# A change to a kernel

A Trainium2 kernel in raw Bass. Each change is traced through the code before it is run; then its result is given, and at the end why.

## The inputs

From the reference program:

~~~python
D_MODEL = 1024
BATCH = 1
SEQ = 256
DEPTH = 2
DEC_BATCH = 1
DEC_SEQ = 64
PAST_LEN = 256
CHUNK = 64
Q_BLOCK = 128
PLE_DIM = 256
EPS = 1e-6
A_HEADS = 8
A_DH = 64
A_DV = 2 * A_DH
A_QK = A_HEADS * 2 * A_DH
A_WIDTH = A_HEADS * A_DV
ROPE_DIM = A_DH // 4
ROPE_THETA = 500000.0
G_HEADS = 4
G_DK = D_MODEL // 2 // G_HEADS
G_DV = D_MODEL // G_HEADS
G_KW = G_HEADS * G_DK
G_VW = G_HEADS * G_DV
G_RANK = 16
G_NORMALIZER = 16.0
SUB = 16
D_FF = ((8 * D_MODEL // 3 + 255) // 256) * 256
IN_SPLITS = (A_QK, A_QK, A_WIDTH, G_KW, G_KW, G_VW, G_VW, G_RANK, D_MODEL, D_MODEL)
IN_WIDTH = A_QK + A_QK + A_WIDTH + G_KW + G_KW + G_VW + G_VW + G_RANK + D_MODEL + D_MODEL
kernel_name = 'chunk_stream_diffattn_gla_hybrid'
~~~

The reference program's inputs, by name, type and shape:

~~~text
x_prompt: float32 [1, 256, 1024]
x_sample: float32 [1, 64, 1024]
p_prompt: float32 [2, 1, 256, 256]
p_sample: float32 [2, 1, 64, 256]
cache_k: float32 [2, 1, 256, 8, 128]
cache_v: float32 [2, 1, 256, 8, 128]
state_gla: float32 [2, 1, 4, 128, 256]
w_in: float32 [2, 1024, 8208]
norm_mix: float32 [2, 1024]
lambda_q1: float32 [2, 64]
lambda_k1: float32 [2, 64]
lambda_q2: float32 [2, 64]
lambda_k2: float32 [2, 64]
a_subln: float32 [2, 128]
w_pa: float32 [2, 1024, 1024]
w_ga2: float32 [2, 16, 512]
b_ga: float32 [2, 512]
g_norm: float32 [2, 256]
w_pb: float32 [2, 1024, 1024]
w_o: float32 [2, 1024, 1024]
norm_ffn: float32 [2, 1024]
w_f1: float32 [2, 1024, 2816]
w_f3: float32 [2, 1024, 2816]
w_f2: float32 [2, 2816, 1024]
norm_ple: float32 [2, 1024]
w_ple: float32 [2, 256, 1024]
w_ple_gate: float32 [2, 1024, 1024]
final_norm: float32 [1024]
~~~

## The kernel

This version passes the check below. Parts that the changes do not touch are left out, as marked.

~~~python
from contextlib import ExitStack
import concourse.bass as bass
from concourse import mybir
F32 = mybir.dt.float32
F32R = mybir.dt.float32r
ALU = mybir.AluOpType
ACT = mybir.ActivationFunctionType
AX = mybir.AxisListType
P = 128
DEPTH = 2
D = 1024
KC = D // P
TP, TS = 256, 64
T = TP + TS
PAST = 256
HEADS, DH, DV = 8, 64, 128
GH, GDK, GDV, RANK = 4, 128, 256, 16
CH = 64
NCH = T // CH
FF = 2816
FC = FF // P
PLE = 256
EPS = 1e-6
LEVELS = [32, 16, 8, 4, 2, 1]
NL = len(LEVELS)
UW = 256
C_Q, C_K, C_V = 0, 1024, 2048
C_QG, C_KG, C_VG, C_RG = 3072, 3584, 4096, 5120
C_AG, C_GA, C_GB = 6144, 6160, 7184
IN_W = 8208
MIX_IT, MIX_N = 4, 16
MRG_IT, MRG_N = 4, 4
OUT_IT, OUT_N = 2, 4
FUP_IT, FUP_N = 11, 4
FDN_IT, FDN_N = 2, 12
PLE_IT, PLE_N = 2, 4
# ... lines 37 to 41 left out
TILES = PLE_0 + PLE_IT * PLE_N
RES_MRG = MRG_0
RES_FUP = RES_MRG + MRG_IT * MRG_N
RESULTS = RES_FUP + FUP_IT * FUP_N
FDN_K = [8, 8, 6]
CREDIT_TILE = 4
CREDIT_RES = 2
K_ID, K_ONE, K_COS, K_SIN, K_RST = 0, 128, 256, 576, 896
K_MASK = 1216
K_ID2 = K_MASK + (NL + 1) * CH
K_MQ = K_ID2 + 64
K_EPS = K_MQ + 128
K_A5 = K_EPS + 1
K_B5 = K_A5 + 5
K_LI = K_B5 + 5
K_GS = K_LI + DEPTH
R_MIX, R_FFN, R_PLE, R_FIN, R_SUB, R_GN, R_BG = 0, 16, 32, 48, 56, 58, 62
NPAR = 70
NCONST = K_GS + NPAR
U_MIX, U_FFN, U_PLE, U_SUB, U_GN, U_BG, U_C5 = 0, 8, 16, 24, 25, 27, 31
NCUR = 36
SWAP = [8 + i for i in range(8)] + list(range(8)) + list(range(16, 32))
def wait_plain(eng, known, sem, value):
    value = eng.to_reg(value)
    eng.wait_ge(known, 16)
    eng.wait_ge(sem, value)
SIGMOID, LN_EXP, SILU = 2, 6, 18
class Steps:
    def __init__(self, eng, sem, base, total):
        self.eng, self.sem, self.base, self.total, self.n = eng, sem, base, total, 0
    def put(self, ins):
        self.n += 1
        ins.then_inc(self.sem, 1)
    def wait(self):
        self.eng.wait_ge(self.sem, self.base + self.n)
    def close(self):
        assert self.n == self.total, (self.n, self.total)
def encoder(nc, A, O):
# ... lines 80 to 103 left out
    def sb(name, shape, dt=F32, where=ctx):
        return where.enter_context(nc.sbuf_tensor(name, shape, dt))
    def sem(name):
        return ctx.enter_context(nc.semaphore(name))
    xT = sb("xT", [P, KC, T])
    x_hi = sb("x_hi", [P, KC, T], F32R)
    x_lo = sb("x_lo", [P, KC, T], F32R)
# ... lines 111 to 113 left out
    cst = sb("cst", [P, NCONST])
    parT = sb("parT", [P, NPAR])
    c5 = sb("c5", [P, DEPTH, 5])
    cur = sb("cur", [P, NCUR])
# ... lines 118 to 124 left out
    with ExitStack() as where:
# ... lines 126 to 128 left out
        E = sb("E", [P, NL + 2, T], where=where)
# ... lines 130 to 132 left out
        kdT = sb("kdT", [P, 3, P], where=where)
# ... lines 134 to 157 left out
        S = sb("S", [P, 4, GDV], where=where)
        S_smp = sb("S_smp", [P, GDV], where=where)
        gab = sb("gab", [P, 2 * KC, T], where=where)
        oag = sb("oag", [P, 2 * KC, T], where=where)
    o_sb, zr, og_t, sig, og_q = vz, vgT, z, rot, qr
    mix_hi, mix_lo = oag[:, 0:KC, :].bitcast(F32R), oag[:, KC:2 * KC, :].bitcast(F32R)
# ... lines 164 to 189 left out
    big = [ctx.enter_context(nc.psum_tensor(f"big{i}", [P, 512], F32)) for i in range(2)]
    X = [ctx.enter_context(nc.psum_tensor(f"X{i}", [P, 512], F32)) for i in range(6)]
    raw_in = [sem("raw_in0"), sem("raw_in1")]
    consts_in = sem("consts_in")
    par_in = sem("par_in")
    x_in = sem("x_in")
    lam_in = sem("lam_in")
    ag_in = sem("ag_in")
# ... lines 198 to 210 left out
    result_read = sem("result_read")
    x_ready = sem("x_ready")
# ... lines 213 to 215 left out
    xhi_ready = sem("xhi_ready")
    xlo_ready = sem("xlo_ready")
    cur_ready = sem("cur_ready")
# ... lines 219 to 227 left out
    gla_qk_ready = sem("gla_qk_ready")
# ... lines 229 to 243 left out
    k_trans = sem("k_trans")
    k_copied = sem("k_copied")
    v_trans = sem("v_trans")
    v_copied = sem("v_copied")
    scores_done = sem("scores_done")
# ... lines 249 to 258 left out
    gates_ready = sem("gates_ready")
# ... lines 260 to 263 left out
    mixlo_ready = sem("mixlo_ready")
# ... lines 265 to 272 left out
    gz_ready = sem("gz_ready")
# ... lines 274 to 285 left out
    act_rms, act_decay, act_mix = sem("act_rms"), sem("act_decay"), sem("act_mix")
    pool_sq, pool_acc = sem("pool_sq"), sem("pool_acc")
    ident = cst[:, K_ID:K_ID + P]
# ... lines 289 to 292 left out
    def bc(ap, shape):
        return ap.broadcast_to(shape)
    def rows(tile):
        return TS if tile == 2 else P
    def halves(ap, h):
        v = ap.rearrange("p (n a h) -> p n a h", a=2, h=h)
        return v[:, :, 0, :], v[:, :, 1, :]
    block = ctx.enter_context(nc.Block())
    @block.sync
    def _(sp):
        sp.dma_start(cst[:, :], A["consts"]).then_inc(consts_in, 16)
        sp.dma_start(x_tok[:, 0:2, :], x_p).then_inc(x_in, 16)
        sp.dma_start(x_tok[0:TS, 2, :], x_s[:, :]).then_inc(x_in, 16)
        def unit(tb, c, src, row0, nrow, col0):
            sp.wait_ge(lo_ready, tb + (2 * c + CREDIT_TILE - 2))
            for r in range(0, nrow, nrow // 2):
                sp.dma_start(w_raw[:, c % 2, r:r + nrow // 2, :],
                             src[:, bass.ds(row0 + r, nrow // 2), bass.ds(col0, UW)]).then_inc(raw_in[c % 2], 16)
        def qk_unit(tb, l, j):
            sp.wait_ge(lo_ready, tb + (CREDIT_TILE - 2))
            for half, col in enumerate((C_QG, C_KG)):
                sp.dma_start(w_raw[:, 0, :, half * P:(half + 1) * P],
                             w_in[:, bass.ds(l * KC, KC), bass.ds(j * P + col, P)]).then_inc(raw_in[0], 16)
# ... lines 316 to 369 left out
    def _(pool):
        for n, key in enumerate(("lambda_q1", "lambda_k1", "lambda_q2", "lambda_k2")):
            pool.dma_start(lrow[:, n, :], A[key].rearrange("(a l) d -> a (l d)", a=1)).then_inc(lam_in, 16)
        pool.sem_inc(stores_left, 1)
        def clear_ssq(sums_seen):
            if sums_seen is not None:
                wait_plain(pool, consts_in, norm_sum, sums_seen)
            nc.gpsimd.memset(ssq[:, :], 0.0).then_inc(pool_acc, 1)
        def square(n, chunk):
            pool.wait_ge(pool_acc, n[1])
            wait_plain(pool, consts_in, x_ready, n[0] + 1)
            nc.gpsimd.tensor_tensor(sqt[:, None, :], xT[:, chunk, :], xT[:, chunk, :], ALU.mult).then_inc(pool_sq, 1)
            pool.wait_ge(pool_sq, n[0] + 1)
            nc.gpsimd.tensor_tensor(ssq[:, :], ssq[:, :], sqt[:, :], ALU.add).then_inc(pool_acc if n[2] else ssq_ready, 1)
# ... lines 384 to 386 left out
        def squares_of_loop(l, norm, iters, per):
            clear_ssq(l * 3 + norm)
            with pool.Fori(0, iters - 1) as j:
                for t in range(per):
                    n = pool.snap(l * 24 + j * per + (8 * norm + t))
                    a = pool.snap(l * 24 + j * per + (8 * norm + t + 1))
                    square((n, a, True), bass.ds(j * per + t, 1))
            for t in range(per):
                c = (iters - 1) * per + t
                n = pool.snap(l * 24 + (8 * norm + c))
                square((n, n + 1, c < KC - 1), slice(c, c + 1))
        with pool.Fori(0, DEPTH) as l:
            with pool.Fori(0, MIX_IT) as j:
                v = pool.snap(l * MIX_IT + j + 1)
                k_count, v_count = pool.snap(v * 7 - 3), pool.snap(v * 4)
                b = E[:, NL + 1, :]
                pool.wait_ge(bcur_ready, v)
                for lev, h in enumerate(LEVELS):
                    first, second = halves(b, h)
# ... lines 406 to 431 left out
    def _(act):
        def hi(tb, tb8, t, nk):
            act.wait_ge(raw_in[(t // 2) % 2], tb8 + 32 * (t // 4 + 1))
            act.wait_ge(tile_done, tb + (t + 1))
            nc.scalar.copy(w_hi[:, t % 4, 0:nk, :], w_raw[:, (t // 2) % 2, 0:nk, (t % 2) * P:(t % 2 + 1) * P]).then_inc(hi_ready, 1)
        def base(l, j, per, first):
            return act.snap(l * TILES + j * per + first), act.snap(l * (8 * TILES) + j * (8 * per) + 8 * first)
        def tables(which):
            act.add_instruction(mybir.InstLoadActFuncSet(name=nc.get_next_instruction_name(), ins=[], outs=[], act_func_set_id=which))
        def rms(out, src, scale, done, steps, arrived, count):
            act.wait_ge(arrived, count)
            steps.put(nc.scalar.activation(out, src[:, 0:T], ACT.Ln, scale=scale, bias=cst[:, K_EPS:K_EPS + 1]))
            steps.wait()
            nc.scalar.activation(out, out, ACT.Exp, scale=-0.5).then_inc(done, 1)
        def norm_input(l, s, col):
            for m in range(KC):
                if m == 0:
                    act.wait_ge(cur_ready, l + 1)
                if s or m == 0:
                    act.wait_ge(x_ready, l * 24 + (8 * s + (m + 1 if s else KC)))
                nc.scalar.activation(x_hi[:, m, :], xT[:, m, :], ACT.Copy, scale=cur[:, col + m:col + m + 1]).then_inc(xhi_ready, 1)
            steps = Steps(act, act_rms, l * 3 + s, 1)
            rms(rstd[:, :], X[0], 1.0 / D, rstd_ready, steps, norm_sum, l * 3 + (s + 1))
            steps.close()
# ... lines 456 to 459 left out
        for t in range(2):
            act.wait_ge(raw_in[0], 32)
            nc.scalar.copy(w_hi[:, t, :, :], w_raw[:, 0, :, t * P:(t + 1) * P]).then_inc(hi_ready, 1)
        act.wait_ge(lsum_ready, 1)
        nc.scalar.activation(lexp[:, :, :], lsum[:, :, :], ACT.Exp).then_inc(lexp_ready, 1)
        with act.Fori(0, DEPTH) as l:
            tables(LN_EXP)
            norm_input(l, 0, U_MIX)
            act.wait_ge(zg_ready, l + 1)
            steps = Steps(act, act_decay, l * 2, 2)
            steps.put(nc.scalar.activation(lg, zg, ACT.Abs))
# ... lines 471 to 475 left out
            with act.Fori(0, MIX_IT) as j:
                tb, tb8 = base(l, j, MIX_N, 0)
                v = act.snap(l * MIX_IT + j + 1)
                st = Steps(act, act_mix, v * 5 - 5, 5)
                def at(per, k):
                    return v * per + (k - per)
                def exps(h):
                    act.wait_ge(negmax_ready, at(2, h + 1))
                    if h:
                        act.wait_ge(att_trans, at(2, 1))
                    for n, (dst, src) in enumerate(((p0[:, 0, :], X[4][:, 2 * P:3 * P]), (p0[:, 1, :], X[5][:, 2 * P:3 * P]),
                                                    (p1[:, 0, :], X[4][:, 0:2 * P]), (p1[:, 1, :], X[5][:, 0:2 * P]),
                                                    (p_s[:, :], X[0][:, 0:PAST + TS]))):
                        nc.scalar.activation(dst, src, ACT.Exp, bias=nb[:, n:n + 1], scale=DH ** -0.5,
                                             accum_out=sums[:, n:n + 1]).then_inc(probs_ready, 1)
                def att_copy(h):
                    act.wait_ge(att_trans, at(2, h + 1))
                    if h:
                        act.wait_ge(pv_done, at(2, 1))
                    src = X[3] if h == 0 else X[4]
                    nc.scalar.copy(attT[:, P:P + 384], src[:, 0:384]).then_inc(att_copied, 1)
                    nc.scalar.copy(attT[0:TS, 512:576], src[0:TS, 384:448]).then_inc(att_copied, 1)
                    nc.scalar.copy(attT[:, 0:P], X[0][:, 0:P]).then_inc(att_copied, 1)
                def o_copy(h, src):
                    act.wait_ge(pv_done, at(2, h + 1))
                    nc.scalar.copy(o_sb[:, h, :], src[:, 0:T]).then_inc(o_squared, 1)
                    if h:
                        act.wait_ge(o_sum, at(2, 1))
                    nc.scalar.activation(o_sq[:, :], src[:, 0:T], ACT.Square).then_inc(o_squared, 1)
                def tok_copy(dst, src, h, done):
                    nc.scalar.copy(dst[:, 0:2, h * P:(h + 1) * P], src[:, 0:2 * P].rearrange("p (a b) -> p a b", a=2)).then_inc(done, 1)
                    nc.scalar.copy(dst[0:TS, 2, h * P:(h + 1) * P], src[0:TS, 2 * P:3 * P]).then_inc(done, 1)
                for t in range(MIX_N):
                    hi(tb, tb8, t + 2, KC)
                    if t == 2:
                        act.wait_ge(args_ready, v * (2 * NL + 1))
                        nc.scalar.activation(E[:, 0:NL + 1, :], E[:, 0:NL + 1, :], ACT.Exp).then_inc(decay_ready, 1)
                        nc.scalar.activation(E[:, NL + 1, :], E[:, NL + 1, :], ACT.Exp).then_inc(decay_ready, 1)
                    if t == 5:
                        act.wait_ge(stores_left, v)
                        for h in range(2):
                            act.wait_ge(k_trans, at(4, 1 + h))
                            tok_copy(k_tok, X[1 + h], h, k_copied)
                        act.wait_ge(k_trans, at(4, 3))
                        nc.scalar.copy(kcT[:, :, :], X[3][:, :].rearrange("p (a b) -> p a b", a=2)).then_inc(k_copied, 1)
                        act.wait_ge(k_trans, at(4, 4))
                        tok_copy(kdT, X[0], 0, k_copied)
                    if t == 7:
                        exps(0)
                    if t == 10:
                        for e in range(2):
# ... lines 527 to 545 left out
                    if t == 15:
                        for e in range(2):
                            act.wait_ge(og_done, at(2, e + 1))
                            nc.scalar.activation(og_q[:, e, :], X[2 + e][:, 0:T], ACT.Square).then_inc(og_squared, 1)
                        rms(rs[:, 0, :], X[1], 1.0 / DV, o_rstd, st, o_sum, at(2, 1))
                o_copy(1, X[0])
                rms(rs[:, 2, :], X[4], 1.0 / GDV, og_rstd, st, og_sum, v)
                rms(rs[:, 1, :], X[5], 1.0 / DV, o_rstd, st, o_sum, at(2, 2))
                st.close()
            for n, c in enumerate(list(range(KC, 2 * KC)) + list(range(KC))):
                if n == 0:
                    act.wait_ge(tile_done, l * TILES + (MRG_0 + CREDIT_TILE))
                if n in (0, KC - 2, KC):
                    act.wait_ge(branch_ready, l * (3 * MIX_IT) + 3 * MIX_IT - {0: 3, KC - 2: 1, KC: 0}[n])
                nc.scalar.copy((x_hi[:, c - KC, :] if c >= KC else a_hi[:, c, :]), oag[:, c, :]).then_inc(bhi_ready, 1)
            act.wait_ge(result_read, l * RESULTS + (RES_MRG + CREDIT_RES))
            for c in (KC, 0):
                nc.scalar.activation(gab[:, c:c + KC, :], gab[:, c:c + KC, :], ACT.Sigmoid).then_inc(gates_ready, 1)
            with act.Fori(0, MRG_IT) as j:
                tb, tb8 = base(l, j, MRG_N, MRG_0)
                for t in range(MRG_N):
                    hi(tb, tb8, t + 2, KC)
                wait_plain(act, consts_in, mixed_ready, l * MRG_IT + j + 1)
                nc.scalar.copy(mix_hi[:, bass.ds(j * 2, 2), :], m2[:, :, :]).then_inc(mixhi_ready, 1)
            with act.Fori(0, OUT_IT) as j:
                tb, tb8 = base(l, j, OUT_N, OUT_0)
                for t in range(OUT_N):
                    hi(tb, tb8, t + 2, KC)
            tables(LN_EXP)
            norm_input(l, 1, U_FFN)
            tables(SILU)
            with act.Fori(0, FUP_IT) as j:
                tb, tb8 = base(l, j, FUP_N, FUP_0)
# ... lines 579 to 585 left out
            for c in range(2):
                act.wait_ge(pe_trans, l * 2 + (c + 1))
                nc.scalar.copy(peT[:, c, :], X[3 + c][:, 0:T]).then_inc(peT_ready, 1)
            with act.Fori(0, FDN_IT) as j:
                tb, tb8 = base(l, j, FDN_N, FDN_0)
                for t in range(FDN_N):
                    hi(tb, tb8, t + 2, FDN_K[(t + 2) // 2 % 3])
            tables(LN_EXP)
            norm_input(l, 2, U_PLE)
            tables(SIGMOID)
            with act.Fori(0, PLE_IT) as j:
                tb, tb8 = base(l, j, PLE_N, PLE_0)
# ... lines 598 to 608 left out
    def _(dve):
# ... lines 610 to 613 left out
        tt = nc.vector.tensor_tensor
        stt = nc.vector.scalar_tensor_tensor
        def lo(tb, t, nk):
            dve.wait_ge(hi_ready, tb + (t + 1))
            tt(w_lo[:, t % 4, 0:nk, :], w_raw[:, (t // 2) % 2, 0:nk, (t % 2) * P:(t % 2 + 1) * P],
               w_hi[:, t % 4, 0:nk, :].bitcast(F32), ALU.subtract).then_inc(lo_ready, 1)
        def lo_input(l, s, col):
            for m in range(KC):
                dve.wait_ge(xhi_ready, l * 24 + (8 * s + m + 1))
                stt(x_lo[:, m, :], xT[:, m, :], cur[:, col + m:col + m + 1], x_hi[:, m, :].bitcast(F32),
                    ALU.mult, ALU.subtract).then_inc(xlo_ready, 1)
        st = Steps(dve, dve_pro, 0, 7)
        for m in range(KC):
            dve.wait_ge(x_trans, m + 1)
            nc.vector.tensor_copy(xT[:, m, :], X[m % 4][:, 0:T]).then_inc(x_ready, 1)
        dve.wait_ge(consts_in, 16)
        dve.wait_ge(par_trans, 1)
        st.put(tt(parT[:, :], X[4][:, 0:NPAR], cst[:, K_GS:K_GS + NPAR], ALU.mult))
        dve.wait_ge(lam_in, 64)
        for n in range(2):
# ... lines 634 to 649 left out
        with dve.Fori(0, DEPTH) as l:
# ... lines 651 to 654 left out
            dve.wait_ge(cur_ready, l + 1)
            dve.wait_ge(ag_in, l * 32 + 32)
            tt(w_agg[:, :, :], w_ag[:, :, :], bc(cur[:, U_MIX:U_MIX + KC, None], [P, KC, RANK]), ALU.mult).then_inc(agg_ready, 1)
            lo_input(l, 0, U_MIX)
            dve.wait_ge(ag_done, l + 1)
            dve.wait_ge(rstd_ready, l * 3 + 1)
            tt(agT[:, :], X[1][0:RANK, 0:T], rstd[0:RANK, :], ALU.mult).then_inc(agT_ready, 1)
# ... lines 662 to 678 left out
                def at(per, k):
                    return v * per + (k - per)
                def result(t):
                    dve.wait_ge(tile_done, tb + (t + 1 + CREDIT_TILE))
                def out_tile(dst, t):
                    result(t)
                    tt(dst, big[t % 2][:, 0:T], rstd[:, :], ALU.mult).then_inc(result_read, 1)
                def written(t):
                    wait_plain(dve, consts_in, result_read, rb + (t + 1 + CREDIT_RES))
                def rope(dst, n):
                    nc.vector.stream_shuffle(rot[:, :, :], z[:, :, :], SWAP).then_inc(shuffled, 1)
                    st.put(tt(dst[:, :, :], z[:, :, :], cos2, ALU.mult))
                    st.wait()
                    dve.wait_ge(sin_ready, at(2, n + 1))
                    tt(dst[:, :, :], dst[:, :, :], rot[:, :, :], ALU.add).then_inc(rope_ready, 1)
                def negmax(h):
                    dve.wait_ge(scores_done, at(2, h + 1))
                    for m in range(2):
                        nc.vector.tensor_reduce(mx[:, m:m + 1], X[4 + m][:, 2 * P:3 * P], AX.X, ALU.max)
                        nc.vector.tensor_reduce(mx[:, 2 + m:3 + m], X[4 + m][:, 0:2 * P], AX.X, ALU.max)
                    st.put(nc.vector.tensor_reduce(mx[:, 4:5], X[0][:, 0:PAST + TS], AX.X, ALU.max))
                    st.wait()
                    nc.vector.tensor_scalar(nb[:, :], mx[:, :], -DH ** -0.5, None, ALU.mult).then_inc(negmax_ready, 1)
                def difference(h):
                    dve.wait_ge(probs_ready, at(10, 5 * h + 5))
                    st.put(nc.vector.reciprocal(coef[:, :], sums[:, :]))
                    st.wait()
                    st.put(tt(coef[:, :], coef[:, :], cur[:, U_C5:U_C5 + 5], ALU.mult))
                    st.wait()
                    nc.vector.tensor_scalar(p0[:, 0, :], p0[:, 0, :], coef[:, 0:1], None, ALU.mult)
                    st.put(nc.vector.tensor_scalar(p1[:, 0, :], p1[:, 0, :], coef[:, 2:3], None, ALU.mult))
                    st.wait()
                    stt(p0[:, 0, :], p0[:, 1, :], coef[:, 1:2], p0[:, 0, :], ALU.mult, ALU.add)
                    stt(p1[:, 0, :], p1[:, 1, :], coef[:, 3:4], p1[:, 0, :], ALU.mult, ALU.add)
                    nc.vector.tensor_scalar(dmat[:, :], cst[:, K_ID2:K_ID2 + TS], coef[:, 4:5], None, ALU.mult).then_inc(maps_ready, 1)
                def state(c, dst, old, src):
                    stt(dst, old, ebl[:, c:c + 1], src, ALU.mult, ALU.add).then_inc(state_ready, 1)
                    dve.wait_ge(state_ready, at(5, {0: 1, 1: 2, 2: 3, 3: 4, 4: 5}[c]))
# ... lines 717 to 790 left out
                def head_out(h):
                    dve.wait_ge(o_rstd, at(2, h + 1))
                    stt(oag[:, bass.ds(j * 2 + h, 1), :], o_sb[:, h:h + 1, :], cur[:, U_SUB:U_SUB + 1], rs[:, h:h + 1, :],
                        ALU.mult, ALU.mult).then_inc(branch_ready, 1)
# ... lines 795 to 799 left out
                tt(oag[:, bass.ds(j * 2 + KC, 2), :], og_t[:, :, :], zr[:, :, :], ALU.mult).then_inc(branch_ready, 1)
                head_out(1)
                st.close()
            for n, c in enumerate(list(range(KC, 2 * KC)) + list(range(KC))):
                dve.wait_ge(bhi_ready, l * (2 * KC) + (n + 1))
                to, hi = (x_lo[:, c - KC, :], x_hi[:, c - KC, :]) if c >= KC else (a_lo[:, c, :], a_hi[:, c, :])
                tt(to, oag[:, c, :], hi.bitcast(F32), ALU.subtract).then_inc(blo_ready, 1)
            with dve.Fori(0, MRG_IT) as j:
                tb = dve.snap(l * TILES + j * MRG_N + MRG_0)
                rb = dve.snap(l * RESULTS + j * MRG_N + RES_MRG)
                for t in range(MRG_N):
                    lo(tb, t + 2, KC)
                    dve.wait_ge(gates_ready, l * 2 + (t // 2 + 1))
                    dve.wait_ge(tile_done, tb + (t + 1 + CREDIT_TILE))
                    c = t % 2 + (KC if t < 2 else 0)
                    tt((m1 if t < 2 else m2)[:, t % 2:t % 2 + 1, :], big[t % 2][:, None, 0:T], gab[:, bass.ds(j * 2 + c, 1), :],
# ... lines 816 to 818 left out
                dve.wait_ge(mixed_ready, l * MRG_IT + j + 1)
                dve.wait_ge(mixhi_ready, l * MRG_IT + j + 1)
                tt(mix_lo[:, bass.ds(j * 2, 2), :], m2[:, :, :], mix_hi[:, bass.ds(j * 2, 2), :].bitcast(F32), ALU.subtract).then_inc(mixlo_ready, 1)
            with dve.Fori(0, OUT_IT) as j:
                tb = dve.snap(l * TILES + j * OUT_N + OUT_0)
                for t in range(OUT_N):
                    lo(tb, t + 2, KC)
                    dve.wait_ge(tile_done, tb + (t + 1 + CREDIT_TILE))
                    x = xT[:, bass.ds(j * 4 + t, 1), :]
                    tt(x, big[t % 2][:, None, 0:T], x, ALU.add).then_inc(x_ready, 1)
            lo_input(l, 1, U_FFN)
            wait_plain(dve, consts_in, rstd_ready, l * 3 + 2)
            with dve.Fori(0, FUP_IT) as j:
                tb = dve.snap(l * TILES + j * FUP_N + FUP_0)
# ... lines 833 to 840 left out
                dve.wait_ge(h_ready, l * FUP_IT + j + 1)
                dve.wait_ge(hhi_ready, l * FUP_IT + j + 1)
                tt(h_lo[:, bass.ds(j * 2, 2), :], f3z[:, :, :], h_hi[:, bass.ds(j * 2, 2), :].bitcast(F32), ALU.subtract).then_inc(hlo_ready, 1)
            with dve.Fori(0, FDN_IT) as j:
                tb = dve.snap(l * TILES + j * FDN_N + FDN_0)
                for t in range(FDN_N):
                    lo(tb, t + 2, FDN_K[(t + 2) // 2 % 3])
                    if t // 2 % 3 == 2:
                        dve.wait_ge(tile_done, tb + (t + 1 + CREDIT_TILE))
                        x = xT[:, bass.ds(j * 4 + (t // 6 * 2 + t % 2), 1), :]
                        tt(x, big[t % 2][:, None, 0:T], x, ALU.add).then_inc(x_ready, 1)
            lo_input(l, 2, U_PLE)
            wait_plain(dve, consts_in, rstd_ready, l * 3 + 3)
            with dve.Fori(0, PLE_IT) as j:
                tb = dve.snap(l * TILES + j * PLE_N + PLE_0)
# ... lines 856 to 873 left out
    def _(pe):
        mm = nc.tensor.matmul
        pe.sem_inc(tile_done, CREDIT_TILE)
        def tile(tb, t, xh, xl, k0=0, nk=KC, start=True, stop=True, chunk_wait=None):
            pe.wait_ge(lo_ready, tb + (t + 1 + CREDIT_TILE))
            out = big[t % 2][:, 0:T]
            for k in range(nk):
                if chunk_wait is not None:
                    pe.wait_ge(chunk_wait[0], chunk_wait[1] + (k + 1))
                wh, wl = w_hi[:, t % 4, k, :], w_lo[:, t % 4, k, :]
                mm(out, wh, xh[:, k0 + k, :], start=start and k == 0, stop=False)
                mm(out, wh, xl[:, k0 + k, :], start=False, stop=False)
                last = mm(out, wl, xh[:, k0 + k, :], start=False, stop=stop and k == nk - 1)
            last.then_inc(tile_done, 1)
        def transposes(out, srcs):
            for i in range(3):
                last = nc.tensor.transpose(out[0:rows(i), i * P:(i + 1) * P], srcs[:, i * P:i * P + rows(i)], ident)
            return last
        def norm_sums(count):
            pe.wait_ge(ssq_ready, count)
            mm(X[0][:, 0:T], ones, ssq[:, :], start=True, stop=True).then_inc(norm_sum, 1)
# ... lines 895 to 904 left out
        nc.tensor.transpose(X[4][:, 0:NPAR], par[:, :], ident[0:NPAR, 0:NPAR]).then_inc(par_trans, 1)
        pe.wait_ge(lneg_ready, 1)
        mm(X[5][:, 0:DEPTH], ones[0:1, :], lneg[:, :], start=True, stop=True).then_inc(lam_bc, 1)
        with pe.Fori(0, DEPTH) as l:
            pe.wait_ge(x_ready, l * 24 + 8)
            pe.wait_ge(agg_ready, l + 1)
            for k in range(KC):
# ... lines 912 to 918 left out
            with pe.Fori(0, MIX_IT) as j:
# ... lines 920 to 923 left out
                def at(per, k):
                    return v * per + (k - per)
                def scores(h):
                    q, k, kc = qr[:, h, :], kr[:, h, :], kcT[:, h, :]
                    mq = cst[0:1, K_MQ:K_MQ + P]
                    for m in range(2):
                        r = slice(m * DH, (m + 1) * DH)
                        for at0, q0, nk in ((0, P, 2 * P), (2 * P, 0, P)):
                            last64 = X[4 + m][:, at0 + nk - CH:at0 + nk]
                            mm(X[4 + m][:, at0:at0 + nk - CH], q[r, q0:q0 + P], k[r, 0:nk - CH], start=True, stop=True)
                            mm(last64, q[r, q0:q0 + P], k[r, nk - CH:nk], start=True, stop=False)
                            mm(last64, mq, cst[0:1, K_ONE:K_ONE + CH], start=False, stop=True)
                    for m in range(2):
                        r = slice(m * DH, (m + 1) * DH)
                        mm(X[0][r, 0:PAST], q[r, TP:T], kc[r, :], start=True, stop=True)
                        last = mm(X[0][r, PAST:PAST + TS], q[r, TP:T], k[r, TP:T], start=True, stop=True)
                    last.then_inc(scores_done, 1)
                def att_transposes(h):
                    out = X[3] if h == 0 else X[4]
                    pe.wait_ge(maps_ready, at(2, h + 1))
                    for i in range(2):
                        nc.tensor.transpose(out[:, i * P:(i + 1) * P], p1[:, 0, i * P:(i + 1) * P], ident)
                    nc.tensor.transpose(X[0][:, 0:P], p0[:, 0, :], ident)
                    for i in range(3):
                        n = rows(i)
                        last = mm(out[0:n, 2 * P + i * TS:2 * P + (i + 1) * TS], p_s[:, i * P:i * P + n], dmat[:, :], start=True, stop=True)
                    last.then_inc(att_trans, 1)
                def values(h, out):
                    c = slice(h * P, (h + 1) * P)
                    pe.wait_ge(att_copied, at(6, 3 * h + 3))
                    mm(out[:, 0:P], v_tok[:, 0, c], attT[:, 0:P], start=True, stop=True)
                    mm(out[:, P:2 * P], v_tok[:, 0, c], attT[:, P:2 * P], start=True, stop=False)
                    mm(out[:, P:2 * P], v_tok[:, 1, c], attT[:, 2 * P:3 * P], start=False, stop=True)
                    mm(out[:, TP:T], v_past[:, 0, c], attT[:, 384:448], start=True, stop=False)
                    mm(out[:, TP:T], v_past[:, 1, c], attT[:, 448:512], start=False, stop=False)
                    mm(out[:, TP:T], v_tok[0:TS, 2, c], attT[0:TS, 512:576], start=False, stop=True).then_inc(pv_done, 1)
                def chunk_rows(c):
                    return slice((c % 2) * CH, (c % 2) * CH + CH)
                def own_sum(c, out):
                    return mm(out, kdT[chunk_rows(c), c // 2, :], vg_tok[chunk_rows(c), c // 2, :], start=True, stop=True)
                for t in range(MIX_N):
                    pe.wait_ge(result_read, rb + (t - 1 + CREDIT_RES))
                    tile(tb, t, x_hi, x_lo, chunk_wait=(xlo_ready, xc) if t == 0 else None)
                    if t == 5:
# ... lines 968 to 971 left out
                        for h in range(2):
                            for i in range(2):
                                last = nc.tensor.transpose(X[3][:, (2 * h + i) * P:(2 * h + i + 1) * P],
                                                           k_raw[:, i, h * P:(h + 1) * P], ident)
                        last.then_inc(k_trans, 1)
                        pe.wait_ge(gla_qk_ready, v)
                        transposes(X[0], E[:, NL, :]).then_inc(k_trans, 1)
                    if t == 6:
                        pe.wait_ge(rope_ready, 2 * v)
                        pe.wait_ge(k_copied, 7 * v)
                        scores(0)
                    if t == 7:
                        for pair in range(3):
                            for c in range(2 * pair, min(2 * pair + 2, NCH)):
                                cols = slice(c * CH, (c + 1) * CH)
# ... lines 987 to 1001 left out
                        pe.wait_ge(att_copied, at(6, 3))
                        scores(1)
                    if t == 11:
                        own_sum(0, X[3][:, 0:GDV])
                        own_sum(2, X[3][:, GDV:2 * GDV]).then_inc(u_done, 1)
                    if t == 12:
                        pe.wait_ge(v_copied, 4 * v)
# ... lines 1009 to 1042 left out
            with pe.Fori(0, MRG_IT) as j:
# ... lines 1044 to 1046 left out
                for t in range(MRG_N):
                    if t == 2:
                        pe.wait_ge(blo_ready, l * (2 * KC) + 2 * KC)
                    pe.wait_ge(result_read, rb + (t - 1 + CREDIT_RES))
                    xh, xl = (x_hi, x_lo) if t < 2 else (a_hi, a_lo)
                    tile(tb, t, xh, xl, chunk_wait=(blo_ready, bc0) if t == 0 else None)
            with pe.Fori(0, OUT_IT) as j:
                tb = pe.snap(l * TILES + j * OUT_N + OUT_0)
                for t in range(OUT_N):
                    if t == 0:
                        pe.wait_ge(mixlo_ready, l * MRG_IT + MRG_IT)
                    pe.wait_ge(x_ready, l * 24 + j * 4 + (8 + t - 1))
                    tile(tb, t, mix_hi, mix_lo)
            def up(j, first):
                tb = pe.snap(l * TILES + j * FUP_N + FUP_0)
                rb = pe.snap(l * RESULTS + j * FUP_N + RES_FUP)
                xc = pe.snap(l * 24 + 8)
                for t in range(FUP_N):
                    pe.wait_ge(result_read, rb + (t - 1 + CREDIT_RES))
                    tile(tb, t, x_hi, x_lo, chunk_wait=(xlo_ready, xc) if first and t == 0 else None)
                    if first and t == 0:
                        norm_sums(l * 3 + 2)
# ... lines 1069 to 1088 left out
            def gate(j, first):
# ... lines 1090 to 1092 left out
                for t in range(PLE_N):
# ... lines 1094 to 1096 left out
                    for c in range(2):
                        last = mm(X[1 + t % 2][:, 0:T], wple[:, t // 2, c, t % 2 * P:(t % 2 + 1) * P], peT[:, c, :],
                                  start=c == 0, stop=c == 1)
                    last.then_inc(ple_done, 1)
                    pe.wait_ge(gz_ready, n8 + (t + 1))
                    tile(tb, t, x_hi, x_lo, chunk_wait=(xlo_ready, xc) if first and t == 0 else None)
                    if first and t == 0:
                        norm_sums(l * 3 + 3)
# ... lines 1105 to 1115 left out
OUTS = [("y_prompt", (1, TP, D)), ("y_sample", (1, TS, D)),
# ... lines 1117 to 1154 left out
def kernel(**inputs):
# ... lines 1156 to 1159 left out
    arrays, A, O = {}, {}, {}
    for name, a in list(inputs.items()) + [("consts", constants())]:
        a = np.ascontiguousarray(a)
        arrays[f"in_{name}"] = a
        A[name] = nc.dram_tensor(f"in_{name}", a.shape, F32, kind="ExternalInput").ap()
    for name, shape in OUTS:
        O[name] = nc.dram_tensor(f"out_{name}", shape, F32, kind="ExternalOutput").ap()
# ... lines 1167 to 1170 left out
~~~

## The check

Each version is built for the chip and then run in the instruction-level simulator with its race detector on. The run must end, and the outputs must be finite and agree with the reference within bounds. A version can fail by a data race, a semaphore race, a deadlock, NaN or inf, wrong values, a read of memory that it has not written, or a refusal by the build. The simulator fills memory that was never written with NaN and refuses most reads of bytes that still belong to an earlier tile.

## Change 1, to the kernel above

~~~diff
--- before.py
+++ after.py
@@ -191,6 +191,7 @@
     X = [ctx.enter_context(nc.psum_tensor(f"X{i}", [P, 512], F32)) for i in range(6)]
     raw_in = [sem("raw_in0"), sem("raw_in1")]
     consts_in = sem("consts_in")
+    tables_in = sem("tables_in")
     par_in = sem("par_in")
     x_in = sem("x_in")
     lam_in = sem("lam_in")
@@ -300,9 +301,10 @@
     block = ctx.enter_context(nc.Block())
     @block.sync
     def _(sp):
-        sp.dma_start(cst[:, :], A["consts"]).then_inc(consts_in, 16)
+        sp.dma_start(cst[:, 0:K_COS], A["consts"][:, 0:K_COS]).then_inc(consts_in, 16)
         sp.dma_start(x_tok[:, 0:2, :], x_p).then_inc(x_in, 16)
         sp.dma_start(x_tok[0:TS, 2, :], x_s[:, :]).then_inc(x_in, 16)
+        sp.dma_start(cst[:, K_COS:NCONST], A["consts"][:, K_COS:NCONST]).then_inc(tables_in, 16)
         def unit(tb, c, src, row0, nrow, col0):
             sp.wait_ge(lo_ready, tb + (2 * c + CREDIT_TILE - 2))
             for r in range(0, nrow, nrow // 2):
@@ -371,6 +373,7 @@
         for n, key in enumerate(("lambda_q1", "lambda_k1", "lambda_q2", "lambda_k2")):
             pool.dma_start(lrow[:, n, :], A[key].rearrange("(a l) d -> a (l d)", a=1)).then_inc(lam_in, 16)
         pool.sem_inc(stores_left, 1)
+        pool.wait_ge(tables_in, 16)
         def clear_ssq(sums_seen):
             if sums_seen is not None:
                 wait_plain(pool, consts_in, norm_sum, sums_seen)
@@ -443,13 +446,9 @@
             steps.put(nc.scalar.activation(out, src[:, 0:T], ACT.Ln, scale=scale, bias=cst[:, K_EPS:K_EPS + 1]))
             steps.wait()
             nc.scalar.activation(out, out, ACT.Exp, scale=-0.5).then_inc(done, 1)
-        def norm_input(l, s, col):
-            for m in range(KC):
-                if m == 0:
-                    act.wait_ge(cur_ready, l + 1)
-                if s or m == 0:
-                    act.wait_ge(x_ready, l * 24 + (8 * s + (m + 1 if s else KC)))
-                nc.scalar.activation(x_hi[:, m, :], xT[:, m, :], ACT.Copy, scale=cur[:, col + m:col + m + 1]).then_inc(xhi_ready, 1)
+        def norm_chunk(l, s, m, col):
+            nc.scalar.activation(x_hi[:, m, :], xT[:, m, :], ACT.Copy, scale=cur[:, col + m:col + m + 1]).then_inc(xhi_ready, 1)
+        def norm_rstd(l, s):
             steps = Steps(act, act_rms, l * 3 + s, 1)
             rms(rstd[:, :], X[0], 1.0 / D, rstd_ready, steps, norm_sum, l * 3 + (s + 1))
             steps.close()
@@ -460,11 +459,17 @@
         for t in range(2):
             act.wait_ge(raw_in[0], 32)
             nc.scalar.copy(w_hi[:, t, :, :], w_raw[:, 0, :, t * P:(t + 1) * P]).then_inc(hi_ready, 1)
+        act.wait_ge(consts_in, 16)
+        act.wait_ge(tables_in, 16)
         act.wait_ge(lsum_ready, 1)
         nc.scalar.activation(lexp[:, :, :], lsum[:, :, :], ACT.Exp).then_inc(lexp_ready, 1)
         with act.Fori(0, DEPTH) as l:
             tables(LN_EXP)
-            norm_input(l, 0, U_MIX)
+            act.wait_ge(cur_ready, l + 1)
+            act.wait_ge(x_ready, l * 24 + KC)
+            for m in range(KC):
+                norm_chunk(l, 0, m, U_MIX)
+            norm_rstd(l, 0)
             act.wait_ge(zg_ready, l + 1)
             steps = Steps(act, act_decay, l * 2, 2)
             steps.put(nc.scalar.activation(lg, zg, ACT.Abs))
@@ -476,7 +481,7 @@
             with act.Fori(0, MIX_IT) as j:
                 tb, tb8 = base(l, j, MIX_N, 0)
                 v = act.snap(l * MIX_IT + j + 1)
-                st = Steps(act, act_mix, v * 5 - 5, 5)
+                st = Steps(act, act_mix, v * 9 - 9, 9)
                 def at(per, k):
                     return v * per + (k - per)
                 def exps(h):
@@ -505,6 +510,15 @@
                 def tok_copy(dst, src, h, done):
                     nc.scalar.copy(dst[:, 0:2, h * P:(h + 1) * P], src[:, 0:2 * P].rearrange("p (a b) -> p a b", a=2)).then_inc(done, 1)
                     nc.scalar.copy(dst[0:TS, 2, h * P:(h + 1) * P], src[0:TS, 2 * P:3 * P]).then_inc(done, 1)
+                def sigmoid(x, first):
+                    for n in range(3):
+                        if n:
+                            wait_plain(act, consts_in, act_mix, v * 9 + (first + n - 9))
+                        ins = nc.scalar.activation(x, x, ACT.Ln if n == 1 else ACT.Exp, scale=1.0 if n == 1 else -1.0,
+                                                   bias=cst[:, K_ONE:K_ONE + 1] if n == 1 else 0.0)
+                        if n < 2:
+                            st.put(ins)
+                    return ins
                 for t in range(MIX_N):
                     hi(tb, tb8, t + 2, KC)
                     if t == 2:
@@ -518,9 +532,9 @@
                             tok_copy(k_tok, X[1 + h], h, k_copied)
                         act.wait_ge(k_trans, at(4, 3))
                         nc.scalar.copy(kcT[:, :, :], X[3][:, :].rearrange("p (a b) -> p a b", a=2)).then_inc(k_copied, 1)
+                    if t == 7:
                         act.wait_ge(k_trans, at(4, 4))
-                        tok_copy(kdT, X[0], 0, k_copied)
-                    if t == 7:
+                        tok_copy(kdT, X[3], 0, k_copied)
                         exps(0)
                     if t == 10:
                         for e in range(2):
@@ -547,10 +561,14 @@
                         for e in range(2):
                             act.wait_ge(og_done, at(2, e + 1))
                             nc.scalar.activation(og_q[:, e, :], X[2 + e][:, 0:T], ACT.Square).then_inc(og_squared, 1)
+                        wait_plain(act, consts_in, result_read, l * RESULTS + j * MIX_N + (14 + CREDIT_RES))
+                        sigmoid(gab[:, bass.ds(j * 2, 2), :], 2).then_inc(gates_ready, 1)
                         rms(rs[:, 0, :], X[1], 1.0 / DV, o_rstd, st, o_sum, at(2, 1))
                 o_copy(1, X[0])
                 rms(rs[:, 2, :], X[4], 1.0 / GDV, og_rstd, st, og_sum, v)
                 rms(rs[:, 1, :], X[5], 1.0 / DV, o_rstd, st, o_sum, at(2, 2))
+                wait_plain(act, consts_in, result_read, l * RESULTS + j * MIX_N + (16 + CREDIT_RES))
+                sigmoid(gab[:, bass.ds(j * 2 + KC, 2), :], 7).then_inc(gates_ready, 1)
                 st.close()
             for n, c in enumerate(list(range(KC, 2 * KC)) + list(range(KC))):
                 if n == 0:
@@ -558,21 +576,22 @@
                 if n in (0, KC - 2, KC):
                     act.wait_ge(branch_ready, l * (3 * MIX_IT) + 3 * MIX_IT - {0: 3, KC - 2: 1, KC: 0}[n])
                 nc.scalar.copy((x_hi[:, c - KC, :] if c >= KC else a_hi[:, c, :]), oag[:, c, :]).then_inc(bhi_ready, 1)
-            act.wait_ge(result_read, l * RESULTS + (RES_MRG + CREDIT_RES))
-            for c in (KC, 0):
-                nc.scalar.activation(gab[:, c:c + KC, :], gab[:, c:c + KC, :], ACT.Sigmoid).then_inc(gates_ready, 1)
             with act.Fori(0, MRG_IT) as j:
                 tb, tb8 = base(l, j, MRG_N, MRG_0)
                 for t in range(MRG_N):
                     hi(tb, tb8, t + 2, KC)
                 wait_plain(act, consts_in, mixed_ready, l * MRG_IT + j + 1)
                 nc.scalar.copy(mix_hi[:, bass.ds(j * 2, 2), :], m2[:, :, :]).then_inc(mixhi_ready, 1)
-            with act.Fori(0, OUT_IT) as j:
+            for j in range(OUT_IT):
                 tb, tb8 = base(l, j, OUT_N, OUT_0)
                 for t in range(OUT_N):
                     hi(tb, tb8, t + 2, KC)
-            tables(LN_EXP)
-            norm_input(l, 1, U_FFN)
+                    if m := j * OUT_N + t:
+                        act.wait_ge(x_ready, l * 24 + (8 + m))
+                        norm_chunk(l, 1, m - 1, U_FFN)
+            act.wait_ge(x_ready, l * 24 + (8 + KC))
+            norm_chunk(l, 1, KC - 1, U_FFN)
+            norm_rstd(l, 1)
             tables(SILU)
             with act.Fori(0, FUP_IT) as j:
                 tb, tb8 = base(l, j, FUP_N, FUP_0)
@@ -586,12 +605,18 @@
             for c in range(2):
                 act.wait_ge(pe_trans, l * 2 + (c + 1))
                 nc.scalar.copy(peT[:, c, :], X[3 + c][:, 0:T]).then_inc(peT_ready, 1)
-            with act.Fori(0, FDN_IT) as j:
+            for j in range(FDN_IT):
                 tb, tb8 = base(l, j, FDN_N, FDN_0)
                 for t in range(FDN_N):
                     hi(tb, tb8, t + 2, FDN_K[(t + 2) // 2 % 3])
+                    m = j * 4 + t // 6 * 2 + t % 2
+                    if t // 2 % 3 == 2 and m:
+                        act.wait_ge(x_ready, l * 24 + (16 + m))
+                        norm_chunk(l, 2, m - 1, U_PLE)
             tables(LN_EXP)
-            norm_input(l, 2, U_PLE)
+            act.wait_ge(x_ready, l * 24 + (16 + KC))
+            norm_chunk(l, 2, KC - 1, U_PLE)
+            norm_rstd(l, 2)
             tables(SIGMOID)
             with act.Fori(0, PLE_IT) as j:
                 tb, tb8 = base(l, j, PLE_N, PLE_0)
@@ -617,16 +642,16 @@
             dve.wait_ge(hi_ready, tb + (t + 1))
             tt(w_lo[:, t % 4, 0:nk, :], w_raw[:, (t // 2) % 2, 0:nk, (t % 2) * P:(t % 2 + 1) * P],
                w_hi[:, t % 4, 0:nk, :].bitcast(F32), ALU.subtract).then_inc(lo_ready, 1)
-        def lo_input(l, s, col):
-            for m in range(KC):
-                dve.wait_ge(xhi_ready, l * 24 + (8 * s + m + 1))
-                stt(x_lo[:, m, :], xT[:, m, :], cur[:, col + m:col + m + 1], x_hi[:, m, :].bitcast(F32),
-                    ALU.mult, ALU.subtract).then_inc(xlo_ready, 1)
+        def lo_chunk(l, s, m, col):
+            dve.wait_ge(xhi_ready, l * 24 + (8 * s + m + 1))
+            stt(x_lo[:, m, :], xT[:, m, :], cur[:, col + m:col + m + 1], x_hi[:, m, :].bitcast(F32),
+                ALU.mult, ALU.subtract).then_inc(xlo_ready, 1)
         st = Steps(dve, dve_pro, 0, 7)
         for m in range(KC):
             dve.wait_ge(x_trans, m + 1)
             nc.vector.tensor_copy(xT[:, m, :], X[m % 4][:, 0:T]).then_inc(x_ready, 1)
         dve.wait_ge(consts_in, 16)
+        dve.wait_ge(tables_in, 16)
         dve.wait_ge(par_trans, 1)
         st.put(tt(parT[:, :], X[4][:, 0:NPAR], cst[:, K_GS:K_GS + NPAR], ALU.mult))
         dve.wait_ge(lam_in, 64)
@@ -655,7 +680,8 @@
             dve.wait_ge(cur_ready, l + 1)
             dve.wait_ge(ag_in, l * 32 + 32)
             tt(w_agg[:, :, :], w_ag[:, :, :], bc(cur[:, U_MIX:U_MIX + KC, None], [P, KC, RANK]), ALU.mult).then_inc(agg_ready, 1)
-            lo_input(l, 0, U_MIX)
+            for m in range(KC):
+                lo_chunk(l, 0, m, U_MIX)
             dve.wait_ge(ag_done, l + 1)
             dve.wait_ge(rstd_ready, l * 3 + 1)
             tt(agT[:, :], X[1][0:RANK, 0:T], rstd[0:RANK, :], ALU.mult).then_inc(agT_ready, 1)
@@ -800,6 +826,7 @@
                 tt(oag[:, bass.ds(j * 2 + KC, 2), :], og_t[:, :, :], zr[:, :, :], ALU.mult).then_inc(branch_ready, 1)
                 head_out(1)
                 st.close()
+            dve.wait_ge(gates_ready, l * (2 * MIX_IT) + 2 * MIX_IT)
             for n, c in enumerate(list(range(KC, 2 * KC)) + list(range(KC))):
                 dve.wait_ge(bhi_ready, l * (2 * KC) + (n + 1))
                 to, hi = (x_lo[:, c - KC, :], x_hi[:, c - KC, :]) if c >= KC else (a_lo[:, c, :], a_hi[:, c, :])
@@ -809,7 +836,6 @@
                 rb = dve.snap(l * RESULTS + j * MRG_N + RES_MRG)
                 for t in range(MRG_N):
                     lo(tb, t + 2, KC)
-                    dve.wait_ge(gates_ready, l * 2 + (t // 2 + 1))
                     dve.wait_ge(tile_done, tb + (t + 1 + CREDIT_TILE))
                     c = t % 2 + (KC if t < 2 else 0)
                     tt((m1 if t < 2 else m2)[:, t % 2:t % 2 + 1, :], big[t % 2][:, None, 0:T], gab[:, bass.ds(j * 2 + c, 1), :],
@@ -819,14 +845,17 @@
                 dve.wait_ge(mixed_ready, l * MRG_IT + j + 1)
                 dve.wait_ge(mixhi_ready, l * MRG_IT + j + 1)
                 tt(mix_lo[:, bass.ds(j * 2, 2), :], m2[:, :, :], mix_hi[:, bass.ds(j * 2, 2), :].bitcast(F32), ALU.subtract).then_inc(mixlo_ready, 1)
-            with dve.Fori(0, OUT_IT) as j:
+            for j in range(OUT_IT):
                 tb = dve.snap(l * TILES + j * OUT_N + OUT_0)
                 for t in range(OUT_N):
                     lo(tb, t + 2, KC)
                     dve.wait_ge(tile_done, tb + (t + 1 + CREDIT_TILE))
-                    x = xT[:, bass.ds(j * 4 + t, 1), :]
-                    tt(x, big[t % 2][:, None, 0:T], x, ALU.add).then_inc(x_ready, 1)
-            lo_input(l, 1, U_FFN)
+                    m = j * 4 + t
+                    x = xT[:, m, :]
+                    tt(x, big[t % 2][:, 0:T], x, ALU.add).then_inc(x_ready, 1)
+                    if m:
+                        lo_chunk(l, 1, m - 1, U_FFN)
+            lo_chunk(l, 1, KC - 1, U_FFN)
             wait_plain(dve, consts_in, rstd_ready, l * 3 + 2)
             with dve.Fori(0, FUP_IT) as j:
                 tb = dve.snap(l * TILES + j * FUP_N + FUP_0)
@@ -841,15 +870,18 @@
                 dve.wait_ge(h_ready, l * FUP_IT + j + 1)
                 dve.wait_ge(hhi_ready, l * FUP_IT + j + 1)
                 tt(h_lo[:, bass.ds(j * 2, 2), :], f3z[:, :, :], h_hi[:, bass.ds(j * 2, 2), :].bitcast(F32), ALU.subtract).then_inc(hlo_ready, 1)
-            with dve.Fori(0, FDN_IT) as j:
+            for j in range(FDN_IT):
                 tb = dve.snap(l * TILES + j * FDN_N + FDN_0)
                 for t in range(FDN_N):
                     lo(tb, t + 2, FDN_K[(t + 2) // 2 % 3])
                     if t // 2 % 3 == 2:
                         dve.wait_ge(tile_done, tb + (t + 1 + CREDIT_TILE))
-                        x = xT[:, bass.ds(j * 4 + (t // 6 * 2 + t % 2), 1), :]
-                        tt(x, big[t % 2][:, None, 0:T], x, ALU.add).then_inc(x_ready, 1)
-            lo_input(l, 2, U_PLE)
+                        m = j * 4 + t // 6 * 2 + t % 2
+                        x = xT[:, m, :]
+                        tt(x, big[t % 2][:, 0:T], x, ALU.add).then_inc(x_ready, 1)
+                        if m:
+                            lo_chunk(l, 2, m - 1, U_PLE)
+            lo_chunk(l, 2, KC - 1, U_PLE)
             wait_plain(dve, consts_in, rstd_ready, l * 3 + 3)
             with dve.Fori(0, PLE_IT) as j:
                 tb = dve.snap(l * TILES + j * PLE_N + PLE_0)
@@ -874,12 +906,12 @@
     def _(pe):
         mm = nc.tensor.matmul
         pe.sem_inc(tile_done, CREDIT_TILE)
-        def tile(tb, t, xh, xl, k0=0, nk=KC, start=True, stop=True, chunk_wait=None):
+        def tile(tb, t, xh, xl, k0=0, nk=KC, start=True, stop=True, chunk_wait=None, per=1):
             pe.wait_ge(lo_ready, tb + (t + 1 + CREDIT_TILE))
             out = big[t % 2][:, 0:T]
             for k in range(nk):
                 if chunk_wait is not None:
-                    pe.wait_ge(chunk_wait[0], chunk_wait[1] + (k + 1))
+                    pe.wait_ge(chunk_wait[0], chunk_wait[1] + (k // per + 1))
                 wh, wl = w_hi[:, t % 4, k, :], w_lo[:, t % 4, k, :]
                 mm(out, wh, xh[:, k0 + k, :], start=start and k == 0, stop=False)
                 mm(out, wh, xl[:, k0 + k, :], start=False, stop=False)
@@ -905,6 +937,7 @@
         nc.tensor.transpose(X[4][:, 0:NPAR], par[:, :], ident[0:NPAR, 0:NPAR]).then_inc(par_trans, 1)
         pe.wait_ge(lneg_ready, 1)
         mm(X[5][:, 0:DEPTH], ones[0:1, :], lneg[:, :], start=True, stop=True).then_inc(lam_bc, 1)
+        pe.wait_ge(tables_in, 16)
         with pe.Fori(0, DEPTH) as l:
             pe.wait_ge(x_ready, l * 24 + 8)
             pe.wait_ge(agg_ready, l + 1)
@@ -974,13 +1007,14 @@
                                 last = nc.tensor.transpose(X[3][:, (2 * h + i) * P:(2 * h + i + 1) * P],
                                                            k_raw[:, i, h * P:(h + 1) * P], ident)
                         last.then_inc(k_trans, 1)
-                        pe.wait_ge(gla_qk_ready, v)
-                        transposes(X[0], E[:, NL, :]).then_inc(k_trans, 1)
                     if t == 6:
                         pe.wait_ge(rope_ready, 2 * v)
+                        pe.wait_ge(k_copied, at(7, 5))
+                        scores(0)
+                        pe.wait_ge(gla_qk_ready, v)
+                        transposes(X[3], E[:, NL, :]).then_inc(k_trans, 1)
+                    if t == 7:
                         pe.wait_ge(k_copied, 7 * v)
-                        scores(0)
-                    if t == 7:
                         for pair in range(3):
                             for c in range(2 * pair, min(2 * pair + 2, NCH)):
                                 cols = slice(c * CH, (c + 1) * CH)
@@ -1050,19 +1084,23 @@
                     pe.wait_ge(result_read, rb + (t - 1 + CREDIT_RES))
                     xh, xl = (x_hi, x_lo) if t < 2 else (a_hi, a_lo)
                     tile(tb, t, xh, xl, chunk_wait=(blo_ready, bc0) if t == 0 else None)
-            with pe.Fori(0, OUT_IT) as j:
+            for j in range(OUT_IT):
                 tb = pe.snap(l * TILES + j * OUT_N + OUT_0)
                 for t in range(OUT_N):
-                    if t == 0:
-                        pe.wait_ge(mixlo_ready, l * MRG_IT + MRG_IT)
-                    pe.wait_ge(x_ready, l * 24 + j * 4 + (8 + t - 1))
-                    tile(tb, t, mix_hi, mix_lo)
+                    if j == 0 and t < 2:
+                        pe.wait_ge(result_read, l * RESULTS + (RES_FUP - 1 + t + CREDIT_RES))
+                    else:
+                        pe.wait_ge(x_ready, l * 24 + (j * 4 + 8 + t - 1))
+                    tile(tb, t, mix_hi, mix_lo, chunk_wait=(mixlo_ready, l * MRG_IT) if j == t == 0 else None, per=2)
             def up(j, first):
                 tb = pe.snap(l * TILES + j * FUP_N + FUP_0)
                 rb = pe.snap(l * RESULTS + j * FUP_N + RES_FUP)
                 xc = pe.snap(l * 24 + 8)
                 for t in range(FUP_N):
-                    pe.wait_ge(result_read, rb + (t - 1 + CREDIT_RES))
+                    if first and t < 2:
+                        pe.wait_ge(x_ready, l * 24 + (8 + KC - 1 + t))
+                    else:
+                        pe.wait_ge(result_read, rb + (t - 1 + CREDIT_RES))
                     tile(tb, t, x_hi, x_lo, chunk_wait=(xlo_ready, xc) if first and t == 0 else None)
                     if first and t == 0:
                         norm_sums(l * 3 + 2)
@@ -1098,7 +1136,10 @@
                         last = mm(X[1 + t % 2][:, 0:T], wple[:, t // 2, c, t % 2 * P:(t % 2 + 1) * P], peT[:, c, :],
                                   start=c == 0, stop=c == 1)
                     last.then_inc(ple_done, 1)
-                    pe.wait_ge(gz_ready, n8 + (t + 1))
+                    if first and t < 2:
+                        pe.wait_ge(x_ready, l * 24 + (16 + KC - 1 + t))
+                    else:
+                        pe.wait_ge(gz_ready, n8 + (t + 1))
                     tile(tb, t, x_hi, x_lo, chunk_wait=(xlo_ready, xc) if first and t == 0 else None)
                     if first and t == 0:
                         norm_sums(l * 3 + 3)
~~~

### Trace

1. Hunks in order.
- New semaphore `tables_in`. The `cst` load splits at `K_COS`=256, columns 0..255 on `consts_in` and the rest on `tables_in`.
- Pool, ACT, DVE and PE each gain `wait_ge(tables_in, 16)`.
- `norm_input` becomes `norm_chunk` and `norm_rstd`. `lo_input` becomes `lo_chunk`.
- `act_mix` goes from 5 to 9 per trip. A new `sigmoid` of Exp, Ln, Exp works in place on `gab`. The ACT.Sigmoid block goes, and `gates_ready` becomes 2 per trip.
- The `kdT` transposes move from X[0] at t=5 to X[3] at t=6, and their copy moves to ACT t=7.
- `tables(LN_EXP)` before norm 1 goes.
- OUT and FDN loops are unrolled on ACT and DVE, and OUT on PE, with norm chunks interleaved.
- PE: `per` in `tile`, and new bank-free waits at the start of OUT, FUP and PLE.

2. Constants. `ident` (0..127) and `ones` (128..255) stay under `consts_in`. K_EPS, the masks, K_GS, K_ID2 and K_MQ fall under `tables_in`. DVE reads K_GS after its new wait. ACT reads K_EPS inside the layer loop, after its wait. PE reads K_MQ in `scores`, after its wait. Pool waits before its compute. The tables DMA waits on nothing, so no cycle forms. Each semaphore has one DMA and a wait for the full 16, the value at which the Trainium skill's DMA page says the data has landed. PE's prologue reads include the transpose of `par` and the `lneg` product, both in the first 256 columns. Some prologue lines are left out.

3. `act_mix`. The old total was 5, and the printed rms calls put 3 (t=15, then two after the loop). The other 2 are therefore in left-out lines before t=15. At t=15 `sigmoid(…, 2)` runs: the first put makes 3 and n=1 waits (v-1)*9+3; the second put makes 4 and n=2 waits 4. The rms calls make 5, 6 and 7. `sigmoid(…, 7)` puts 8, waits 8, puts 9, waits 9. `close` sees 9. For v=1 the waits are 3, 4, 8, 9, and for v=8 they are 66, 67, 71, 72. Every in-place read after write has its wait.

4. Does the formula give a sigmoid? exp(-x), then ln(1·e+1) with bias `cst[:, K_ONE]`=1, then exp(-that) = 1/(1+e^-x). Exp and Ln belong to the LN_EXP set in force. The operands are fp32 in SBUF with a [P,1] bias, which is legal. Normalised inputs keep e^-x finite.

5. Is `gab` written before the sigmoid reads it? The first waits for 14 results plus credit 2, tiles 0..13; the second for 16. `out_tile` increments `result_read` on the write itself. That tiles 12 and 13 fill the low half and 14 and 15 the high half is in left-out lines. The split order C_GA, C_GB fits, but it is not printed.
Could ACT at t=15 block DVE's result 13? That result needs PE tile 13, hence hi(13), issued at ACT t=11. The first o_rstd comes after this wait, so a DVE wait on it ahead of result 13 would hang, and those DVE lines are left out. The second sigmoid comes after all the rms signals, so it withholds none of the tail's rstd values.

6. `gates_ready`. Increments are 8 per layer. DVE waits l*8+8, that is 8 then 16, before the blo loop, so all merge reads of `gab` follow. ACT's last sigmoid needs result 15, which precedes DVE's wait in its own order. No cycle.

7. `kdT` move. Per trip k_trans goes 1, 2 (X[1], X[2]), 3 (X[3] past), now 4 at t=6. k_copied goes 4 after k_tok, 5 after kcT, 7 after kdT. PE at t=6 waits at(7,5)=7v-2, which is 5 when v=1, so kcT exists and X[3] is drained. `scores(0)` writes X[4], X[5] and X[0], and then the transposes enter X[3]. Was the old wait on 7v covering X[0], X[4] or X[5] too? The previous trip's ACT reads of these (o_copy from X[0], rms from X[4] and X[5]) precede this trip's kcT copy on ACT's FIFO queue, and the 5th k_copied comes after them. ACT t=7 waits k_trans 4, copies X[3][0:384], and PE t=7 waits 7v before its next X use, so `att_transposes(0)` into X[3] comes later still.
Cycle? ACT at t=7 needs PE t=6, which needs k_copied 5 from ACT t=5, rope results, and `gla_qk_ready`, which PE formerly needed even earlier. None needs ACT t=7. Pool's `v*7-3` asks for the 4th copy, whose place is unchanged. E[:, NL] is read one tile later; its next writer is in left-out lines.

8. OUT loop. m=0: ACT does hi(2) and no chunk. m=1: hi(3), waits x_ready 9 (l=0), writes x_hi[0]. Is PE still reading x_hi for MRG? x_ready 9 needs OUT tile 0 finished, and the PSUM page says matmuls complete in program order, so MRG is over. DVE m=1: lo(3), adds into xT[1], then `lo_chunk(0)` waits xhi_ready 9, which ACT gives after x_ready 9. DVE's lo(m+2) needs hi(m+2), issued before ACT's wait at m. ACT's x_ready 8+m needs DVE's result m-1, which precedes DVE's own wait for chunk m-1. No cycle. Last: x_ready 16, chunk 7. `lo_chunk` reads a DVE-written xT only through the ACT chain, which starts from that write's completion.

9. FDN. Ends are at t=4,5,10,11, giving m=0..3, then 4..7. ACT at t=5 waits x_ready 17 and writes x_hi[0]; DVE t=4 has produced it, with hi(6) already done at ACT t=4. At j=1,t=4, m=4 waits 20, produced at j=0,t=11. FUP's x_hi readers precede any FDN tile on PE. After m=7, the final wait is 24. Copy needs no special table, as it is in every set, and LN_EXP is reloaded before `norm_rstd(l, 2)`.

10. PE bank waits. OUT tile 0 waits for result_read RES_FUP-1+2, so merge tile 14 (big[0]) is read. Tile 1 waits RES_FUP+2, so tile 15 (big[1]) is read. Mix chunks: k=0,1 wait l*4+1 and k=6,7 wait l*4+4, matching two chunks per mixlo increment. Tile m≥2 waits x_ready 8+m-1, so tile m-2 is read.
FUP: xlo_ready 9 now arrives early, so does it still protect big? No, but x_ready 15 covers OUT tile 6 in big[0] and 16 covers tile 7 in big[1]. Chunk waits 9..16 cover x_lo and x_hi.
PLE: x_ready 23 and 24 do the same for FDN. The replaced gz_ready waits at t<2 are met by the credit; where it is given is in left-out lines.

11. Removed table load. With ACT.Sigmoid gone, nothing printed leaves LN_EXP between the layer start and `norm_rstd(l, 1)`, so Ln and Exp remain right. The extra snaps of the unrolled loops are few.

12. Weighing. No printed place breaks. The riskiest new access is tile 0 of FUP writing big[0] while the last OUT results are read; `pe.wait_ge(x_ready, l * 24 + (8 + KC - 1 + t))` closes it. Remaining doubt lies in the left-out `gab` tile order, DVE's o_rstd waits and the later writer of E. The forecast is a pass.

Verdict before the run: it passes the check (chance of passing: 82 in 100).

### Result

The version passed the check.

## Why change 1 passed

A near version failed with a data race:

~~~text
PsumBankConflict: PSUM bank conflict (core 0): DVE READ(X4) and the earlier PE WRITE(X4) both use PSUM bank 6, partitions 0-31, and nothing orders them: the earlier instruction is PE instruction #234 and engine DVE is only synchronized with PE instructions through #233.
Prior Instruction I-3260 :  PE Matmult wait:S[gla_qk_ready]>=R[PE_tmp_3187] out=[dt.float32@X4_set+384:[[512, 128], [1, 128]]] in=[dt.float32@cst_set:[[1939, 128], [1, 128]], dt.float32@E_set+1920:[[2560, 128], [1, 128]]] start_tensor_calc=True stop_tensor_calc=True is_transpose=True tile_size=(128, 128) tile_position=(0, 0) 
[cut]
~~~

From that version to this one (the hunks that bear on the fault; 3 others are left out):

~~~diff
--- before.py
+++ after.py
@@ -402,5 +402,5 @@
             with pool.Fori(0, MIX_IT) as j:
                 v = pool.snap(l * MIX_IT + j + 1)
-                k_count, v_count = pool.snap(v * 8 - 4), pool.snap(v * 4)
+                k_count, v_count = pool.snap(v * 7 - 3), pool.snap(v * 4)
                 b = E[:, NL + 1, :]
                 pool.wait_ge(bcur_ready, v)
@@ -535,6 +535,5 @@
                     if t == 7:
                         act.wait_ge(k_trans, at(4, 4))
-                        for i, bank in enumerate((X[4], X[5], X[0])):
-                            nc.scalar.copy(kdT[0:rows(i), i, :], bank[0:rows(i), 3 * P:4 * P]).then_inc(k_copied, 1)
+                        tok_copy(kdT, X[3], 0, k_copied)
                         exps(0)
                     if t == 10:
@@ -1011,11 +1010,10 @@
                     if t == 6:
                         pe.wait_ge(rope_ready, 2 * v)
-                        pe.wait_ge(k_copied, at(8, 5))
+                        pe.wait_ge(k_copied, at(7, 5))
                         scores(0)
                         pe.wait_ge(gla_qk_ready, v)
-                        for i, bank in enumerate((X[4], X[5], X[0])):
-                            last = nc.tensor.transpose(bank[0:rows(i), 3 * P:4 * P], E[:, NL, i * P:i * P + rows(i)], ident)
-                        last.then_inc(k_trans, 1)
+                        transposes(X[3], E[:, NL, :]).then_inc(k_trans, 1)
                     if t == 7:
+                        pe.wait_ge(k_copied, 7 * v)
                         for pair in range(3):
                             for c in range(2 * pair, min(2 * pair + 2, NCH)):
@@ -1039,5 +1037,4 @@
                         scores(1)
                     if t == 11:
-                        pe.wait_ge(k_copied, 8 * v)
                         own_sum(0, X[3][:, 0:GDV])
                         own_sum(2, X[3][:, GDV:2 * GDV]).then_inc(u_done, 1)
~~~

The easiest place to break was the moved `kdT` transpose at PE t=6. It follows `scores(0)`, whose `last.then_inc(scores_done, 1)` frees DVE to run `negmax`, which reads X[4], X[5] and X[0]. PE's next instruction waits only for `gla_qk_ready`, which does not order it after DVE's reads.

The near version put its first transpose in `bank[0:rows(i), 3 * P:4 * P]` with bank X[4]. The message names that write, `X4_set+384`, against a DVE READ(X4), both in bank 6, with DVE synchronized only through #233. The reader is likely `negmax`, and #233 likely the matmul that signals `scores_done`. Disjoint columns do not help: the PSUM page's rule, which the message applies, is bank and quadrant.

This version writes `transposes(X[3], E[:, NL, :])`, a bank that `scores` and `negmax` do not touch. `pe.wait_ge(k_copied, at(7, 5))` proves that ACT's kcT copy has left X[3]. ACT copies `kdT` only after `k_trans` at(4, 4), and `pe.wait_ge(k_copied, 7 * v)` at t=7 holds PE's later work until that copy ends. The counts agree: 4 for `k_tok`, 1 for kcT, 2 for `kdT`, with Pool's `v * 7 - 3` at the fourth.

The trace in hindsight. The forecast was right. Step 7 decided it, following `k_copied` 5 and 7 and the free X[3]. It listed "scores(0) writes X[4], X[5] and X[0]" but did not name DVE's `negmax` as the concurrent reader that makes the choice of X[3] matter. Its earlier-reader check named ACT only.

Step 12 ranked the FUP write to big[0] as riskiest; its counts, 15 and 16, hold, and the near version's message says nothing about that write. Steps 3, 5, 7 and 10 leaned on left-out lines: the two early `act_mix` steps, the `gab` tile order and DVE's o_rstd waits, the next writer of E, and the `gz_ready` credit. The pass settles these for the simulator; a chip run is not run.

To carry over. To carry over: when a PE write is moved after a matmul group whose semaphore releases another engine, check that its bank and quadrant are not ones which that engine then reads or writes, even in other columns, unless the two are ordered one way or the other (PE after those accesses, or those accesses after the PE write), and that the new bank is known to be drained.
